# A change to a kernel

A Trainium2 kernel in Tile. Each change is traced through the code before it is run; then its result is given, and at the end why.

## The inputs

From the reference program:

~~~python
D_MODEL = 1024
BATCH = 1
SEQ = 256
DEPTH = 2
D_MIX = D_MODEL
HEAD_DIM = 64
A_HEADS = 6
A_DIM = A_HEADS * HEAD_DIM
IDX_HEADS = 4
IDX_DIM = 64
TOPK_MAX = 256
Q_BLOCK = 128
B_HEADS = 6
B_DK = 64
B_DV = 64
B_DIM = B_HEADS * B_DV
HGRN_CHUNK = 64
C_GROUPS = 4
C_DIM = D_MIX - A_DIM - B_DIM
C_GROUP_DIM = C_DIM // C_GROUPS
C_CHUNK = 128
ROPE_THETA = 10000.0
F_DENSE = 2816
N_EXPERTS = 8
TOP_K = 2
F_EXPERT = 3584
N_DENSE = (DEPTH + 1) // 2
N_MOE = DEPTH // 2
EPS = 1e-6
IN_WIDTHS = (A_DIM, HEAD_DIM, HEAD_DIM, IDX_HEADS * IDX_DIM, IDX_DIM, IDX_HEADS, B_HEADS * B_DK, B_HEADS * B_DK, B_HEADS * B_DV, B_HEADS * B_DV, 2 * C_DIM)
IN_DIM = sum(IN_WIDTHS)
kernel_name = "hybrid_dsa_hgrn2_gmlp_moe_block"
_drawn_inputs = setup_inputs
def setup_inputs(seed: int = 0) -> dict:
    key = jax.random.key(seed)
    ks = jax.random.split(key, 24)
    nrm = lambda k, shape, s: jax.random.normal(k, shape, jnp.float32) * s
    x = nrm(ks[0], (BATCH, SEQ, D_MODEL), 1.0)
    c = nrm(ks[1], (BATCH, D_MODEL), 1.0)
    offsets = jax.random.randint(ks[2], (BATCH, 1), 0, 4096, dtype=jnp.int32)
    positions = offsets + jnp.arange(SEQ, dtype=jnp.int32)[None, :]
    return {
        "x": x,
        "c": c,
        "positions": positions,
        "w_ada": nrm(ks[3], (DEPTH, D_MODEL, 6 * D_MODEL), 0.5 * D_MODEL ** -0.5),
        "b_ada": nrm(ks[4], (DEPTH, 6 * D_MODEL), 0.02),
        "g_norm_mix": 1.0 + nrm(ks[5], (DEPTH, D_MODEL), 0.02),
        "g_norm_ffn": 1.0 + nrm(ks[6], (DEPTH, D_MODEL), 0.02),
        "w_in": nrm(ks[7], (DEPTH, D_MODEL, IN_DIM), D_MODEL ** -0.5),
        "w_out": nrm(ks[8], (DEPTH, D_MIX, D_MODEL), D_MIX ** -0.5),
        "hgrn_lb_logits": nrm(ks[9], (DEPTH, B_HEADS * B_DK), 0.5),
        "hgrn_out_norm": 1.0 + nrm(ks[10], (DEPTH, B_DV), 0.02),
        "gmlp_vnorm_g": 1.0 + nrm(ks[11], (DEPTH, C_DIM), 0.02),
        "gmlp_vnorm_b": nrm(ks[12], (DEPTH, C_DIM), 0.02),
        "gmlp_w_s": nrm(ks[13], (DEPTH, C_GROUPS, C_CHUNK, C_CHUNK), C_CHUNK ** -0.5),
        "gmlp_b_s": 1.0 + nrm(ks[14], (DEPTH, C_GROUPS, C_CHUNK), 0.02),
        "ffn_w_gate": nrm(ks[15], (N_DENSE, D_MODEL, F_DENSE), D_MODEL ** -0.5),
        "ffn_w_up": nrm(ks[16], (N_DENSE, D_MODEL, F_DENSE), D_MODEL ** -0.5),
        "ffn_w_down": nrm(ks[17], (N_DENSE, F_DENSE, D_MODEL), F_DENSE ** -0.5),
        "moe_w_router": nrm(ks[18], (N_MOE, D_MODEL, N_EXPERTS), D_MODEL ** -0.5),
        "moe_w_gate": nrm(ks[19], (N_MOE, N_EXPERTS, D_MODEL, F_EXPERT), D_MODEL ** -0.5),
        "moe_w_up": nrm(ks[20], (N_MOE, N_EXPERTS, D_MODEL, F_EXPERT), D_MODEL ** -0.5),
        "moe_w_down": nrm(ks[21], (N_MOE, N_EXPERTS, F_EXPERT, D_MODEL), F_EXPERT ** -0.5),
        "g_final": 1.0 + nrm(ks[22], (D_MODEL,), 0.02),
    }
def setup_inputs(seed=0):
    import zlib
    import numpy as np
    out = dict(_drawn_inputs(seed))
    spreads = {}
    factors = {'g_norm_mix': 3.318,
     'g_norm_ffn': 3.084,
     'hgrn_out_norm': 7.275,
     'gmlp_vnorm_g': 8.0,
     'gmlp_vnorm_b': 23.982,
     'gmlp_b_s': 8.0,
     'g_final': 8.046}
    for name, (base, spread) in spreads.items():
        noise = np.random.default_rng([zlib.crc32(name.encode()), seed]).standard_normal(out[name].shape)
        drawn = base * np.exp(spread * noise) if base else spread * noise
        out[name] = __import__('jax').numpy.asarray(drawn.astype(out[name].dtype))
    for name, factor in factors.items():
        out[name] = (out[name] * factor).astype(out[name].dtype)
    return out
~~~

## The kernel

This version passes the check below. Parts that the changes do not touch are left out, as marked.

~~~python
import math
from contextlib import ExitStack
import concourse.bass as bass
import concourse.tile as tile
from concourse import mybir
from concourse._compat import with_exitstack
F32 = mybir.dt.float32
F32R = mybir.dt.float32r
BF16 = mybir.dt.bfloat16
I32 = mybir.dt.int32
U32 = mybir.dt.uint32
AF = mybir.ActivationFunctionType
OP = mybir.AluOpType
AX = mybir.AxisListType
PSUM = bass.MemoryType.PSUM
P = 128
S = 256
D = 1024
KC = D // P
NL = 2
F_DENSE = 2816
F_EXP = 3584
NE = 8
# ... lines 24 to 29 left out
GROUPS = "bf bg bq iq tb aq cu cv".split()
C_ID, C_TRI, C_ONE, C_IOTA = (P * i for i in range(4))
C_MEAN = 4 * P
C_I8 = C_MEAN + 1
C_HALF = C_I8 + NE
C_FRQ = C_HALF + 1
C_SGN = C_FRQ + 1
C_W = C_SGN + 1
F_SW32, F_SW64, F_INV, F_TRIL = (P * i for i in range(4))
F_RST = 4 * P
F_BLK = F_RST + S
F_W = F_BLK + 2
NEG = -1.0e30
ORDER = ["bf bg bq iq ada ada tb ada aq cu cv ada", "bf iq bq tb aq cu bg cv"]
# ... lines 44 to 51 stand in the diff
TWO_PI_A = 6.28125
TWO_PI_B = 0.0019350051879882812
TWO_PI_C = 2.0 * math.pi - TWO_PI_A - TWO_PI_B
@with_exitstack
def trunk(ctx: ExitStack, tc: tile.TileContext, I, out):
    nc = tc.nc
    V, A, G, T = nc.vector, nc.scalar, nc.gpsimd, nc.tensor
    base = ctx.enter_context(tc.tile_pool(name="base", bufs=1))
# ... lines 60 to 67 stand in the diff
    ps = ctx.enter_context(tc.tile_pool(name="ps", bufs=1, space=PSUM))
    def ph(name, w=512):
        return ps.tile([P, 512], F32, tag="ph", name=name, bufs=2)[:, :w]
    def pt(name, w=512):
        return ps.tile([P, 512], F32, tag="pt", name=name, bufs=2)[:, :w]
    def pb(name, w=512):
        return ps.tile([P, 512], F32, tag="pb", name=name, bufs=3)[:, :w]
    def pc(name, w=512):
        return ps.tile([P, 512], F32, tag="pc", name=name, bufs=1)[:, :w]
    late1 = hold.tile([P, 4096], F32, tag="late1", name="late1")
    late2 = hold.tile([P, 4096], F32, tag="late2", name="late2")
    def three(t, i, n=3):
        return t[:, i * S:(i + n) * S].rearrange("p (a s) -> p a s", a=n)
    qz_ = late1[:, :6 * S].rearrange("p (a e s) -> p a e s", a=3, e=2)
    hx_ = [three(late1, 6), three(late1, 9)]
    hb_ = three(late1, 12)
    cos_ = late1[:, 15 * S:]
    R_ = three(late2, 0, 6)
    lg_ = three(late2, 6, 6)
    vb_ = late2[:, 12 * S:15 * S].rearrange("p (t c) -> p t c", t=2)
    kB_ = late2[:, 15 * S:]
    def load_raw(src, name, cuts=1):
        n = 1
        for s in src.shape[1:]:
            n *= s
        t = rawp.tile([P, 4096], F32, tag="raw", name=name)
        v = t[:, :n]
        if len(src.shape) == 3:
            src = src.rearrange("p k n -> p (k n)")
        n //= cuts
        for i in range(cuts):
            nc.sync.dma_start(v[:, i * n:(i + 1) * n], src[:, i * n:(i + 1) * n])
        return v
    def late(ins):
        tc.keep_in_program_order(ins)
    def split(v, name, pin=False):
        n = v.shape[1]
        hi = wp.tile([P, 1024], F32R, tag="whi", name="h_" + name)[:, :n]
        lo = wp.tile([P, 1024], F32R, tag="wlo", name="l_" + name)[:, :n]
        A.copy(hi, v)
        x = V.tensor_tensor(lo, v, hi.bitcast(F32), op=OP.subtract)
        if pin:
            late(x)
        return hi, lo
    def mm3(o, a, b, first, last):
        T.matmul(o, a[0], b[0], start=first, stop=False)
        T.matmul(o, a[1], b[0], start=False, stop=False)
        T.matmul(o, a[0], b[1], start=False, stop=last)
    condb = fbase.tile([P, D], F32, name="condb")
    nc.sync.dma_start(condb, I["c"].to_broadcast([P, D]))
    bada = fbase.tile([P, NL, 48], F32, name="bada")
    A.dma_start(bada, I["b_ada"])
    gn = base.tile([P, 2 * NL + 1, KC], F32, name="gn")
    A.dma_start(gn, I["gn"])
    cst = base.tile([P, C_W], F32, name="cst")
    G.dma_start(cst, I["cst"])
    csf = fbase.tile([P, F_W], F32, name="csf")
    xT = base.tile([P, KC, S], F32, name="xT")
    A.dma_start(xT, I["xT"])
    posi = fp.tile([P, S], I32, tag="rz", name="posi", bufs=2)
    G.dma_start(posi, I["pos"].to_broadcast([P, S]))
    lbl = fbase.tile([P, NL, 3], F32, name="lbl")
    G.dma_start(lbl, I["lbl"])
    lmask = fbase.tile([P, len(FINE), 64], I32, name="lmask")
    gv = fbase.tile([P, NL, 2, 2], F32, name="gv")
    onorm = fbase.tile([P, NL], F32, name="onorm")
    wr = fbase.tile([P, KC, NE], F32, name="wr")
# ... lines 135 to 143 stand in the diff
    A.activation(condb, condb, AF.Silu)
    mods = [[(base if l else fbase).tile([P, KC], F32, name=f"mod{l}_{i}") for i in range(6)] for l in range(NL)]
    def ada(l, j):
        w = load_raw(I["w_ada"][l, j], f"ada{l}_{j}", 4 if l == 0 and j < 4 else 1)
        i, c = j // 2, 4 * (j % 2)
        m = mods[l][i]
        for q in range(4):
            sc = w[:, q * D:(q + 1) * D]
            V.tensor_tensor_reduce(sc, sc, condb, scale=1.0, scalar=0.0,
                                   op0=OP.mult, op1=OP.add, accum_out=m[:, c + q:c + q + 1])
        V.tensor_tensor(m[:, c:c + 4], m[:, c:c + 4], bada[:, l, 4 * j:4 * j + 4], op=OP.add)
    def ada_steps(l, j):
        w = load_raw(I["w_ada"][l, j], f"ada{l}_{j}")
# ... lines 157 to 159 left out
        for q in range(4):
            sc = w[:, q * D:(q + 1) * D]
            x = V.tensor_tensor_reduce(sc, sc, condb, scale=1.0, scalar=0.0,
                                       op0=OP.mult, op1=OP.add, accum_out=m[:, c + q:c + q + 1])
            late(x)
            if q < 3:
                yield
        V.tensor_tensor(m[:, c:c + 4], m[:, c:c + 4], bada[:, l, 4 * j:4 * j + 4], op=OP.add)
    def mod(l, i):
        return mods[l][i]
    class Norm:
        def __init__(self, name, bank=pc, tmp=None, direct=False):
            self.name, self.n, self.bank, self.route, self.direct = name, 0, bank, None, direct
            self.tmp = tmp or (lambda k: sml.tile([P, S], F32, tag="sq", name=f"sq{name}{k}", bufs=2))
        def mean(self, v, first, last):
            for t in range(2):
                T.matmul(self.acc[:, t:t + 1], v[:, t * P:(t + 1) * P], cst[:, C_MEAN:C_MEAN + 1],
                         start=first and t == 0, stop=last, skip_group_check=True)
        def square(self, k):
            first, last = self.n == 0, self.n == KC - 1
            if first:
                self.acc = self.bank("ms" + self.name)
            if first and not self.direct:
                s_ = self.sum = sml.tile([P, S], F32, tag="sqs", name="sqs" + self.name, bufs=1)
            else:
                s_ = self.tmp(k)
            A.activation(s_, xT[:, k], AF.Square)
            if self.direct:
                self.mean(s_, first, last)
            elif not first:
                V.tensor_tensor(self.sum, self.sum, s_, op=OP.add)
            if self.route is not None:
                for t in range(2):
                    T.matmul(self.acc[:, 8 + 8 * t:16 + 8 * t], xT[:, k, t * P:(t + 1) * P], self.route[:, k],
                             start=first and t == 0, stop=last, skip_group_check=True)
            if last and not self.direct:
                self.mean(self.sum, self.route is None, True)
            self.n += 1
        def rsqrt(self):
            return rsqrt(self.acc[:, 0:2], 2, self.name)
        def factor(self):
            y = self.rsqrt()
            rb = pb("rb" + self.name, S)
            for t in range(2):
                T.matmul(rb[:, t * P:(t + 1) * P], y[:, t:t + 1].to_broadcast([P, P]), ident, start=True, stop=True)
            return rb
    def norm_mod(norm, gain, sc, sh, name):
        rb = norm.factor()
        tc.no_sync_barrier()
        am = sml.tile([P, KC], F32, tag="am", name="am" + name)
        V.scalar_tensor_tensor(am, sc, 1.0, gain, op0=OP.add, op1=OP.mult)
        both = hold.tile([P, 2, KC, S], F32R, tag="hold", name="h" + name)
        hi, lo = both[:, 0], both[:, 1]
# ... lines 213 to 222 left out
        ang = sml.tile([P, S], F32, tag="sq", name="ang", bufs=2)
        n = sml.tile([P, S], F32, tag="sq", name="angn", bufs=2)
# ... lines 225 to 227 left out
        V.tensor_scalar(n, n, MAGIC, None, op0=OP.subtract)
# ... lines 229 to 233 left out
        A.activation(ct, ang, AF.Sin, scale=0.5)
        V.tensor_tensor(ct, ct, ct, op=OP.mult)
# ... lines 236 to 256 left out
    chosen, gated = set(), set()
    def tick(n=1):
        for _ in range(n):
# ... lines 260 to 267 left out
    early = {}
    def first_piece(w, ncol, name):
        early[name] = split(w[:, :D // ncol * ncol], f"{name}0")
    def pieces(w, ncol, name):
        kk = D // ncol
        for k in range(KC):
            if k % kk == 0:
                if k:
                    tick()
                piece = early.pop(name, None) or split(w[:, k * ncol:min(k + kk, KC) * ncol], f"{name}{k}")
            yield tuple(x[:, (k % kk) * ncol:(k % kk + 1) * ncol] for x in piece)
        tick()
    def proj_feat(w, h, ncol, name, put, late=False):
        bk = [pb(f"{name}p{c}") for c in range((ncol + S - 1) // S)]
        os = [bk[c // 2][:, (c % 2) * S:(c % 2) * S + S] for c in range(ncol // P)]
        rounds = (((0, 0), (1, 0)), ((0, 1),)) if late else (((0, 0), (1, 0), (0, 1)),)
        wks = pieces(w, ncol, name)
        for n, ij in enumerate(rounds):
# ... lines 286 to 290 left out
            for k, wk in enumerate(wks):
                for c, o in enumerate(os):
                    x, y = tuple(x[:, c * P:(c + 1) * P] for x in wk), (h[0][:, k], h[1][:, k])
                    for i, j in ij:
                        T.matmul(o, x[i], y[j], start=k + i + j + c % 2 == 0, stop=k == KC - 1 and j == 1,
                                 skip_group_check=True)
        for c, o in enumerate(os):
            put(c, o)
    def proj_tok(w, h, ncol, name, put):
        os = [pb(f"{name}p{t}", ncol) for t in range(2)]
# ... lines 301 to 327 left out
        for g2 in range(2):
# ... lines 329 to 340 left out
    def hgrn(l, qz, kkT, lf, at, vtok, sg, done):
# ... lines 342 to 357 left out
        V.tensor_tensor(bk, b, bk, op=OP.subtract)
# ... lines 359 to 422 left out
        for hp in range(3):
            o = bk[hp // 2][:, (hp % 2) * S:(hp % 2) * S + S]
            for e in range(2):
                rows = slice(64 * e, 64 * e + 64)
# ... lines 427 to 431 left out
            sq = sml.tile([P, S], F32, tag="sq", name=f"hsq{l}_{hp}", bufs=2)
# ... lines 433 to 438 left out
            rb = ph(f"hr{l}_{hp}", S)
# ... lines 440 to 446 left out
    def topk(l, R, kB, iws, bias):
        scores = {}
        for t in (1, 0):
# ... lines 450 to 452 left out
            for e in range(2):
                o = pt(f"ix{l}_{t}{e}").rearrange("p (a s) -> p a s", a=2)[:, :, :n]
                rows = slice(64 * e, 64 * e + 64)
# ... lines 456 to 459 left out
            sc = bias[t][:, :n]
# ... lines 461 to 475 left out
        def close(t):
            sc = scores[t]
# ... lines 478 to 488 left out
    def attend(l, t, R, kB, vtok, bias, oa):
# ... lines 490 to 499 left out
        sm = sml.tile([P, 6], F32, tag="sm", name=f"sm{l}_{t}")
        for e in range(2):
            hs = slice(3 * e, 3 * e + 3)
            rows = slice(64 * e, 64 * e + 64)
# ... lines 504 to 526 left out
        for e in range(2):
            rows = slice(64 * e, 64 * e + 64)
# ... lines 529 to 542 left out
    def mixers(l, h, adas, norm, nxt):
# ... lines 544 to 558 left out
        sg = fp.tile([P, 3, S], F32, tag="sg", name=f"sg{l}")
# ... lines 560 to 562 left out
        at = fp.tile([P, 2, 6, P], F32, tag="at", name=f"at{l}")
# ... lines 564 to 568 left out
        bias = [fp.tile([P, S], F32, tag="score", name=f"sc{l}_{t}", bufs=2) for t in range(2)]
# ... lines 570 to 596 left out
        def put_q(c, o):
            for e in range(2):
                rows = slice(64 * e, 64 * e + 64)
# ... lines 600 to 636 left out
        rest = [(j, ada_steps(l, j)) for j in adas]
# ... lines 638 to 642 left out
        def parts(ks, src, tags):
# ... lines 644 to 683 left out
    def accumulate(l, acc, mix, w, k):
# ... lines 685 to 689 left out
        for m in range(KC):
            o = acc[m % 4][:, (m // 4) * S:(m // 4) * S + S]
            sl = slice(m * P, m * P + P)
# ... lines 693 to 695 left out
    def add_gated(k, o, gate):
        V.scalar_tensor_tensor(xT[:, k], o, gate[:, k:k + 1], xT[:, k], op0=OP.mult, op1=OP.add)
# ... lines 698 to 702 left out
    def dense_ffn(h, gate, adas, norm, nxt):
        acc = [(ph, ph, pt, pt)[i](f"fa{i}") for i in range(4)]
        nf = F_DENSE // P
        def up(f):
# ... lines 707 to 728 left out
            ah = fp.tile([P, S], F32R, tag="score", name=f"fah{f}", bufs=2)
            al = sml.tile([P, S], F32R, tag="sq", name=f"fal{f}", bufs=2)
# ... lines 731 to 733 left out
        def down(f, w, ah, al):
            dn = split(w[:, 2 * D:3 * D], f"f{f}_2")
            for m in range(KC):
                o = acc[m % 4][:, (m // 4) * S:(m // 4) * S + S]
                sl = slice(m * P, m * P + P)
                first = f == 0 and m < 4
                T.matmul(o, dn[0][:, sl], ah, start=first, stop=False, skip_group_check=True)
                T.matmul(o, dn[1][:, sl], ah, start=False, stop=False, skip_group_check=True)
                T.matmul(o, dn[0][:, sl], al, start=False, stop=f == nf - 1, skip_group_check=True)
        prev = None
        na = len(adas)
        for f in range(nf):
# ... lines 746 to 748 left out
            prev = cur
# ... lines 750 to 752 left out
        down(nf - 1, *prev)
        for m in range(KC):
            add_gated(m, acc[m % 4][:, (m // 4) * S:(m // 4) * S + S], gate)
            norm.square(m)
    rt = {}
    def to_tokens(k):
        f, q = divmod(k, 4)
# ... lines 760 to 762 left out
        if q == 0:
            for t in range(2):
                rt["tok"][f, t] = ((ph, pt), (pt, pb))[f][t](f"ht{t}{f}")
        v = rt["v"][k // 6][:, k % 6]
        A.activation(v, xT[:, k], AF.Copy, scale=rt["am"][:, k:k + 1])
        for t in range(2):
            T.transpose(rt["tok"][f, t][:, q * P:(q + 1) * P], v[:, t * P:(t + 1) * P], ident)
    def warm(n, v):
        for _ in range(n):
            late(T.matmul(rt["idle"], ident, v, start=True, stop=True))
    def first_moe(norm):
        am = rt["am"] = base.tile([P, KC], F32, name="amr")
        V.scalar_tensor_tensor(am, mod(1, 4), 1.0, gn[:, 3], op0=OP.add, op1=OP.mult)
        o = pt("rsh", NE)
        v = fbase.tile([P, KC, NE], F32, name="rshk")
        V.tensor_tensor(v, wr, mod(1, 3).unsqueeze(2).to_broadcast([P, KC, NE]), op=OP.mult)
        u = fbase.tile([P, NE], F32, name="rshs")
        V.tensor_reduce(u, v.rearrange("p k e -> p e k"), axis=AX.X, op=OP.add)
        T.matmul(o, ones, u, start=True, stop=True)
        sh = rt["shift"] = base.tile([P, NE], F32, name="rshift")
        V.tensor_copy(sh, o)
# ... lines 784 to 805 stand in the diff
            for i in range(cuts):
                nc.sync.dma_start(t[:, i * n:(i + 1) * n], src[:, i * n:(i + 1) * n])
            return t
        weights = {}
        last = [(NE - 1, NB - 1, n) for n in "gud"] + [(NE - 1, NB - 2, "d")]
        def block(e, fb, n):
            if (e, fb, n) in weights:
                return weights.pop((e, fb, n))
# ... lines 814 to 822 stand in the diff
        lgs = mp.tile([P, 2, NE], F32, name="lgs")
        for t in range(2):
# ... lines 825 to 834 stand in the diff
        m8 = mp.tile([P, 2, 8], F32, name="rm8")
        ix = mp.tile([P, 2, 8], U32, name="rix")
        ixf = mp.tile([P, 2, 2], F32, name="rixf")
        wt = mp.tile([P, 2, 2], F32, name="rwt")
        oh = mp.tile([P, 2, NE], F32, name="roh")
        both = mp.tile([P, 2, NE], F32, name="rboth")
        i8 = cst[:, C_I8:C_I8 + NE]
        for t in range(2):
            V.max(m8[:, t], lgs[:, t])
            V.max_index(ix[:, t], m8[:, t], lgs[:, t])
        V.tensor_copy(ixf, ix[:, :, 0:2])
        i8b = i8.unsqueeze(1).to_broadcast([P, 2, NE])
        V.tensor_tensor(mask, i8b, ixf[:, :, 0:1].to_broadcast([P, 2, NE]), op=OP.is_equal)
        V.tensor_tensor(oh, i8b, ixf[:, :, 1:2].to_broadcast([P, 2, NE]), op=OP.is_equal)
        V.tensor_tensor(both, mask, oh, op=OP.add)
        pos = pc("pos", 2 * NE).rearrange("p (t e) -> p t e", t=2)
        tri = cst[:, C_TRI:C_TRI + P]
        T.matmul(pos[:, 0], tri, both[:, 0], start=True, stop=True)
        T.matmul(pos[:, 1], tri, both[:, 1], start=True, stop=False)
# ... lines 854 to 871 stand in the diff
        most = mp.tile([P, 1], F32, name="most")
        mosti = mp.tile([P, 1], I32, name="mosti")
        def gates():
            V.tensor_scalar(wt[:, :, 0], wt[:, :, 1], 1.0, None, op0=OP.add)
            V.reciprocal(wt[:, :, 0], wt[:, :, 0])
            V.tensor_tensor(wt[:, :, 1], wt[:, :, 1], wt[:, :, 0], op=OP.mult)
            for t in range(2):
                V.tensor_scalar(gate[:, t], mask[:, t], wt[:, t, 0:1], None, op0=OP.mult)
                V.scalar_tensor_tensor(gate[:, t], oh[:, t], wt[:, t, 1:2], gate[:, t], op0=OP.mult, op1=OP.add)
            n = pb("counts", NE)
            T.matmul(n, ones, both[:, 0], start=True, stop=False)
# ... lines 883 to 982 stand in the diff
        todo = []
        prev = None
# ... lines 985 to 1068 stand in the diff
    for k in range(KC):
        norm.square(k)
    for j in range(4):
        ada(0, j)
    for i, n in enumerate(ORDER[0].split()[:2]):
        g = GROUPS.index(n)
        win[0, g] = load_raw(I[f"w_in{g}"][0], f"win0_{g}", 4 if i == 0 else 1)
    for t, n in ((csf, "csf"), (lmask, "lmask"), (gv, "gv"), (onorm, "onorm"), (wr, "wr")):
        nc.sync.dma_start(t, I[n])
    for l in range(NL):
        h = norm_mod(norm, gn[:, l], mod(l, 1), mod(l, 0), f"m{l}")
        norm = Norm(f"f{l}", ph)
        mixers(l, h, list(range(4, 10)) if l == 0 else list(range(ADA1, 12)), norm,
               (lambda: [w_ffn(f) for f in range(2)]) if l == 0 else ahead_moe)
        if l == 0:
            h = norm_mod(norm, gn[:, 2 + l], mod(l, 4), mod(l, 3), f"f{l}")
            norm = Norm("m1", direct=True)
            dense_ffn(h, mod(l, 5), [(0, 10), (0, 11)] + [(1, j) for j in range(ADA1)], norm, lambda: ahead(1))
    front.close()
    moe(norm)
def constants():
# ... lines 1090 to 1094 left out
    c[:, C_MEAN] = 1.0 / D
# ... lines 1096 to 1098 left out
    c[:, C_I8:C_I8 + NE] = np.arange(NE)
# ... lines 1100 to 1115 left out
def layout(x, c, positions, w_ada, b_ada, g_norm_mix, g_norm_ffn, w_in, w_out, hgrn_lb_logits, hgrn_out_norm,
# ... lines 1117 to 1122 left out
    a["xT"] = ac(x[0].T.reshape(KC, P, S).transpose(1, 0, 2))
    a["c"] = ac(c)
    a["pos"] = ac(positions.reshape(1, S))
    a["w_ada"] = ac(w_ada.reshape(NL, D, 12, 4, P).transpose(0, 2, 4, 3, 1).reshape(NL, 12, P, 4 * D))
    a["b_ada"] = ac(b_ada.reshape(NL, 48, P).transpose(2, 0, 1))
    g = np.concatenate([g_norm_mix, g_norm_ffn, g_final[None]])
    a["gn"] = ac(g.reshape(2 * NL + 1, KC, P).transpose(2, 0, 1))
    a["lbl"] = ac(hgrn_lb_logits.reshape(NL, 3, P).transpose(2, 0, 1))
# ... lines 1131 to 1134 left out
    for i, gr in enumerate(groups):
        w = np.concatenate(gr, 2)
        a[f"w_in{i}"] = ac(w.reshape(NL, KC, P, -1).transpose(0, 2, 1, 3))
    w = w_out.reshape(NL, KC, P, D)[:, [3, 4, 5, 6, 7, 0, 1, 2]]
    a["w_out"] = ac(w.reshape(NL, 2, 4, P, D).transpose(0, 1, 3, 2, 4).reshape(NL, 2, P, 4096))
    a["gv"] = ac(np.stack([gmlp_vnorm_g, gmlp_vnorm_b], 1).reshape(NL, 2, 2, P).transpose(3, 0, 1, 2))
    a["gbs"] = ac(gmlp_b_s.reshape(NL, 4, 1, P))
    a["gw"] = ac(gmlp_w_s.transpose(0, 3, 1, 2))
    nf = F_DENSE // P
    fg, fu = (w[0].reshape(KC, P, nf, P).transpose(2, 1, 0, 3).reshape(nf, P, D) for w in (ffn_w_gate, ffn_w_up))
    a["ffn"] = ac(np.concatenate([fg, fu, ffn_w_down[0].reshape(nf, P, D)], 2))
    a["wr"] = ac(moe_w_router[0].reshape(KC, P, NE).transpose(1, 0, 2))
    nb = F_EXP // 512
    for n, w in (("mg", moe_w_gate), ("mu", moe_w_up)):
        a[n] = ac(w[0].reshape(NE, KC, P, nb, 512).transpose(0, 3, 2, 1, 4))
    a["md"] = ac(moe_w_down[0].reshape(NE, nb, 4, P, D).transpose(0, 1, 3, 2, 4))
    return a
def kernel(**inputs):
    import numpy as _np
    import concourse.bacc as _bacc
# ... lines 1155 to 1166 stand in the diff
~~~

## The check

Each version is built for the chip and then run in the instruction-level simulator with its race detector on. The run must end, and the outputs must be finite and agree with the reference within bounds. A version can fail by a data race, a semaphore race, a deadlock, NaN or inf, wrong values, a read of memory that it has not written, or a refusal by the build. The simulator fills memory that was never written with NaN and refuses most reads of bytes that still belong to an earlier tile. Tile gives a tile its slot at its first write; tiles of one tag take their slots in the order in which the code first writes them, while other ready work may be reordered; a deadlock over slots is found when the kernel is built. The race detector takes semaphore waits and drains, with what follows from them, as order. Queue order serves between TensorE's matmuls and transposes, except in the row-tile case below; on another engine it does not order a compute instruction's write after an earlier compute instruction's read, whatever the distance. It also counts as data races, when nothing orders them, two engines on one PSUM bank and 32-partition quadrant, reads included; two matmuls from different row tiles of one tiling mode into one bank and quadrant; and two Pool instructions in which different Q7 cores both read or both write the same 16 partitions, the cores being counted from each operand's start partition. A wait on an engine's compute instruction covers its earlier compute instructions. Most reads of SBUF or PSUM bytes last written under another tensor's name are refused, padding included.

## Change 1, to the kernel above

~~~diff
--- before.py
+++ after.py
@@ -44,8 +44,8 @@
 AHEAD = 3
 ADA1 = 11
 PRIORITY = {"hgrn": 60}
-SPARE = (7, 15)
-CYCLE = "raw hold late1 raw raw late2 raw".split()
+CYCLE = "raw hold late1 raw raw late2 raw sp0 sp1 sp2".split()
+CAP = 96
 NEXT = 4
 SENT = -3.0e38
 MAGIC = 12582912.0
@@ -60,8 +60,8 @@
     rawp = ctx.enter_context(tc.tile_pool(name="rawp", bufs=4))
     hold = ctx.enter_context(tc.tile_pool(name="hold", bufs=1))
     tiny = ctx.enter_context(tc.tile_pool(name="tiny", bufs=2))
-    wp = ctx.enter_context(tc.tile_pool(name="wp", bufs=4))
     front = ctx.enter_context(ExitStack())
+    wp = front.enter_context(tc.tile_pool(name="wp", bufs=4))
     fbase = front.enter_context(tc.tile_pool(name="fbase", bufs=1))
     fp = front.enter_context(tc.tile_pool(name="fp", bufs=1))
     sml = front.enter_context(tc.tile_pool(name="sml", bufs=2))
@@ -135,9 +135,9 @@
     ident = cst[:, C_ID:C_ID + P]
     ones = cst[:, C_ONE:C_ONE + P]
     iota = cst[:, C_IOTA:C_IOTA + P]
-    def rsqrt(x, n, name):
-        a = tiny.tile([P, n], F32, tag=f"rs_a{n}", name="rsa" + name)
-        y = tiny.tile([P, n], F32, tag=f"rs_y{n}", name="rsy" + name)
+    def rsqrt(x, n, name, pool=tiny):
+        a = pool.tile([P, n], F32, tag=f"rs_a{n}", name="rsa" + name)
+        y = pool.tile([P, n], F32, tag=f"rs_y{n}", name="rsy" + name)
         V.tensor_scalar(a, x, EPS, None, op0=OP.add)
         G.tensor_tensor(y, a, cst[:, C_HALF:C_HALF + 1].to_broadcast([P, n]), op=OP.pow)
         return y
@@ -784,22 +784,17 @@
         norm.route = sml.tile([P, KC, NE], F32, name="rw", bufs=1)
         V.tensor_tensor(norm.route, wr, am.unsqueeze(2).to_broadcast([P, KC, NE]), op=OP.mult)
     def ahead_moe():
-        w = load_raw(I["mg"][0, 0], "mg0_0")
-        early["w"] = w
-        early["g0_0_0"] = split(w[:, :1024], "g0_0_0")
+        early["w"] = load_raw(I["mg"][0, 0], "mg0_0")
     def moe(norm):
         NB = F_EXP // 512
         mst = ctx.enter_context(ExitStack())
         mp = mst.enter_context(tc.tile_pool(name="mp", bufs=1, reuse_waits="tile"))
         loads = []
         def load(src, name, cuts=1):
-            n = len(loads)
+            tag = CYCLE[len(loads) % len(CYCLE)]
             loads.append(name)
-            if n in SPARE:
-                t = mp.tile([P, 4096], F32, tag="spare", name=name)
-            else:
-                tag = CYCLE[(n - sum(x < n for x in SPARE)) % len(CYCLE)]
-                t = (rawp if tag == "raw" else hold).tile([P, 4096], F32, tag=tag, name=name)
+            pool = rawp if tag == "raw" else mp if tag[:2] == "sp" else hold
+            t = pool.tile([P, 4096], F32, tag=tag, name=name)
             if len(src.shape) == 3:
                 src = src.rearrange("p k n -> p (k n)")
             n = 4096 // cuts
@@ -814,9 +809,8 @@
             return load(I["m" + n][e, fb], f"m{n}{e}_{fb}", 4 if (e, fb, n) in last else 1)
         weights[0, 0, "g"] = early.pop("w")
         loads.append("mg0_0")
-        for x in "u0 g1 u1 d0 g2 u2 d1".split():
+        for x in "u0 g1 u1 d0 g2 u2 d1 g3 u3".split():
             weights[0, int(x[1]), x[0]] = block(0, int(x[1]), x[0])
-        perm = {}
         rt["idle"] = pb("idle", P)
         warm(WARM, norm.sum[:, :P])
         y = norm.rsqrt()
@@ -825,10 +819,10 @@
             V.scalar_tensor_tensor(lgs[:, t], norm.acc[:, 8 + 8 * t:16 + 8 * t], y[:, t:t + 1], rt["shift"],
                                    op0=OP.mult, op1=OP.add)
         tc.no_sync_barrier()
-        def select(e, first, name):
-            s = mp.tile([P, 2, P], F32R, tag="sel", name="sel" + name)
+        def select(at, e, n, name):
+            s = mp.tile([P, 2, P], F32, tag="sel", name="sel" + name, bufs=2)[:, :, :n]
             for t in range(2):
-                V.tensor_scalar(s[:, t], iota, float(first), posm[:, t, e:e + 1], op0=OP.add, op1=OP.is_equal)
+                V.tensor_scalar(s[:, t], iota[:, :n], at[:, t, e:e + 1], None, op0=OP.is_equal)
             return s
         mask = mp.tile([P, 2, NE], F32, name="mask")
         gate = mp.tile([P, 2, NE], F32, name="gate")
@@ -854,18 +848,17 @@
         T.matmul(pos[:, 1], ones, both[:, 0], start=False, stop=True)
         posm = mp.tile([P, 2, NE], F32, name="posm")
         V.tensor_scalar(posm, both, -4096.0, 4096.0, op0=OP.mult, op1=OP.add)
-        hth = mp.tile([P, 2, D], F32R, name="hth")
-        htl = mp.tile([P, 2, D], F32R, name="htl")
+        ht = mp.tile([P, 2, D], F32, name="ht")
         for f in range(2):
             for t in range(2):
                 o, sl = rt["tok"][f, t], slice(512 * f, 512 * f + 512)
-                A.activation(hth[:, t, sl], o, AF.Copy, scale=y[:, t:t + 1])
-                x = V.scalar_tensor_tensor(htl[:, t, sl], o, y[:, t:t + 1], hth[:, t, sl].bitcast(F32),
-                                           op0=OP.mult, op1=OP.subtract)
-                late(x)
+                if f == 0 or t == 0:
+                    A.activation(ht[:, t, sl], o, AF.Copy, scale=y[:, t:t + 1])
+                else:
+                    V.tensor_scalar(ht[:, t, sl], o, y[:, t:t + 1], None, op0=OP.mult)
             if f == 0:
                 V.tensor_tensor(posm, posm, pos[:, 0:2], op=OP.add)
-                first = select(0, 0, "e0")
+                first = select(posm, 0, CAP, "e0")
         V.tensor_tensor(wt[:, :, 1], m8[:, :, 1], m8[:, :, 0], op=OP.subtract)
         A.activation(wt[:, :, 1], wt[:, :, 1], AF.Exp)
         A.preload_act_table_set("silu_and_others")
@@ -883,100 +876,151 @@
             T.matmul(n, ones, both[:, 1], start=False, stop=True)
             V.tensor_reduce(most, n, axis=AX.X, op=OP.max)
             V.tensor_copy(mosti, most)
+        g5m = mp.tile([P, 512], F32, name="g5m")
+        g5x = mp.tile([P, S], F32, name="g5x")
+        grow = mp.tile([P, D], F32, name="grow")
+        xtok = mp.tile([P, 2, D], F32, name="xtok")
+        def rows(o, col, n, w):
+            k = 0
+            for j in range(n):
+                ps_ = slice(j * P // n, (j + 1) * P // n)
+                for i in range(w // P):
+                    T.matmul(o[ps_, i * P:(i + 1) * P], col[:, k:k + 1].to_broadcast([P, P // n]), ident,
+                             start=True, stop=True, skip_group_check=True)
+                    k += 1
+        def row_steps():
+            def gated():
+                o = pc("g5")
+                rows(o, mod(1, 5), 2, 512)
+                A.copy(g5m, o)
+                o = pb("g5x", S)
+                rows(o, mod(1, 5), 4, S)
+                V.tensor_copy(g5x, o)
+            def final(f):
+                o = pc(f"gf{f}")
+                rows(o, gn[:, 4, 4 * f:4 * f + 4], 1, 512)
+                A.copy(grow[:, f * 512:f * 512 + 512], o)
+            def tokens(t):
+                for f in range(2):
+                    o = (pc, pb)[f](f"xt{t}{f}")
+                    for q in range(4):
+                        T.transpose(o[:, q * P:(q + 1) * P], xT[:, 4 * f + q, t * P:(t + 1) * P], ident)
+                    (A.copy, V.tensor_copy)[f](xtok[:, t, f * 512:f * 512 + 512], o)
+            return [gated, lambda: tokens(0), lambda: tokens(1), lambda: final(0), lambda: final(1)]
         def gather4(s, f, name, bank=pc):
-            o = bank(f"ga{name}_{f}")
+            n = s.shape[2]
+            o = bank(f"ga{name}_{f}", 4 * n)
             for q in range(4):
-                k, n = 4 * f + q, 0
+                k = 4 * f + q
                 for t in range(2):
-                    for part in (hth, htl):
-                        T.matmul(o[:, q * P:(q + 1) * P], part[:, t, k * P:(k + 1) * P], s[:, t],
-                                 start=n == 0, stop=n == 3)
-                        n += 1
+                    T.matmul(o[:, q * n:(q + 1) * n], ht[:, t, k * P:(k + 1) * P], s[:, t], start=t == 0, stop=t == 1)
             return o.rearrange("p (k s) -> p k s", k=4)
-        def slot_gate(s, e, name):
-            o = pc("sg" + name, 1)
+        def gated_sel(at, e, n, first, name):
+            s = mp.tile([P, 2, P], F32, tag="selg", name="selg" + name, bufs=2)
+            r = P // n
+            i = iota[:, first:first + n]
+            if r > 1:
+                i = i.unsqueeze(1).to_broadcast([P, r, n])
             for t in range(2):
-                T.matmul(o, s[:, t].bitcast(F32), gate[:, t, e:e + 1], start=t == 0, stop=t == 1)
-            g = mp.tile([P, 1], F32, tag="sgate" + name[0], name="sgs" + name, bufs=4)
-            V.tensor_copy(g, o)
+                v = s[:, t].rearrange("p (r n) -> p r n", r=r) if r > 1 else s[:, t]
+                V.tensor_scalar(v, i, at[:, t, e:e + 1], gate[:, t, e:e + 1], op0=OP.is_equal, op1=OP.mult)
+            return s
+        def scatter_mat(ss, name):
+            o = pc("sm" + name, len(ss) * S)
+            for i, s in enumerate(ss):
+                for t in range(2):
+                    T.transpose(o[:, i * S + t * P:i * S + (t + 1) * P], s[:, t], ident)
+            g = mp.tile([P, 2, S], F32, tag="scat" + name[0], name="scat" + name)[:, :len(ss)]
+            A.copy(g.rearrange("p a s -> p (a s)"), o)
             return g
-        def scatter_mat(s, name):
-            o = pc("sm" + name, S)
-            for t in range(2):
-                T.transpose(o[:, t * P:(t + 1) * P], s[:, t].bitcast(F32), ident)
-            g = (mp.tile([P, S], F32R, tag="scat", name="scat" + name) if name[0] == "e" else
-                 mp.tile([P, 512], F32R, tag="atl", name="scat" + name, bufs=2)[:, :S])
-            A.copy(g, o)
-            return g
-        def scatter2(y, g, f, name, bank=pc, norm=None):
-            o = bank(f"sc{name}_{f}")
-            for i in range(2):
-                m = 2 * f + i
-                for n in range(2):
-                    T.matmul(o[:, i * S:(i + 1) * S], y[:, n, m * P:(m + 1) * P], g, start=n == 0, stop=n == 1)
-            for i in range(2):
-                add_gated(2 * f + i, o[:, i * S:(i + 1) * S], mod(1, 5))
-                if norm:
-                    norm.square(2 * f + i)
+        def add_tok(t, f, o):
+            x = xtok[:, t, f * 512:f * 512 + 512]
+            V.tensor_tensor(x, x, o, op=OP.add)
+        def scatter(ys, g, t, name):
+            ym, yx = ys
+            os = [(pc, pb)[f](f"sc{name}{t}{f}") for f in range(2)]
+            ts = slice(t * P, t * P + P)
+            for f in range(2):
+                r = slice(64 * f, 64 * f + 64)
+                T.matmul(os[f], g[r, 0, ts], ym[r], start=True, stop=False, skip_group_check=True)
+            for n, j in enumerate((0, 2, 1, 3)):
+                r = slice(32 * j, 32 * j + 32)
+                T.matmul(os[j // 2][:, (j % 2) * S:(j % 2) * S + S], g[r, 1, ts], yx[r],
+                         start=False, stop=n > 1, skip_group_check=True)
+            for f in range(2):
+                add_tok(t, f, os[f])
         sels, hgs = {}, {}
         def gather_steps(e):
             def start():
-                sels[e] = select(e, 0, f"e{e}") if e else first
-                if e % 2:
-                    if not perm:
-                        perm["t"] = mp.tile([P, 4096], F32R, tag="spare", name="perm")
-                    hgs[e] = tuple(perm["t"][:, i:i + 1024].rearrange("p (k s) -> p k s", k=KC) for i in (2048, 3072))
-                else:
-                    hgs[e] = (mp.tile([P, KC, P], F32R, tag="hgh", name=f"hgh{e}"),
-                              mp.tile([P, KC, P], F32R, tag="hgl", name=f"hgl{e}"))
+                sels[e] = select(posm, e, CAP, f"e{e}") if e else first
+                hgs[e] = mp.tile([P, KC, CAP], F32, tag="hg", name=f"hg{e}", bufs=2)
             def half(f):
                 o = gather4(sels[e], f, f"e{e}", pc if e else pb)
                 for q in range(4):
                     k = 4 * f + q
                     sh = mod(1, 3)[:, k:k + 1]
-                    A.activation(hgs[e][0][:, k], o[:, q], AF.Identity, bias=sh)
-                    V.scalar_tensor_tensor(hgs[e][1][:, k], o[:, q], sh, hgs[e][0][:, k].bitcast(F32),
-                                           op0=OP.add, op1=OP.subtract)
+                    if q % 2:
+                        V.tensor_scalar(hgs[e][:, k], o[:, q], sh, None, op0=OP.add)
+                    else:
+                        A.activation(hgs[e][:, k], o[:, q], AF.Identity, bias=sh)
             return [start, lambda: half(0), lambda: half(1)]
+        def half(w, hg, name, bank):
+            o = bank("p" + name, S)
+            for k in range(KC):
+                for j in range(2):
+                    T.matmul(o[64 * j:64 * j + 64], hg[:, k, :64], w[:, k * 512 + j * S:k * 512 + j * S + S],
+                             start=k == 0, stop=k == KC - 1, skip_group_check=True)
+            return o
+        def rest(wg, wu, hg, name):
+            o = ph("r" + name, S)
+            for k in range(KC):
+                for j in range(4):
+                    w = (wu, wg)[j // 2]
+                    c = k * 512 + (j % 2) * S
+                    T.matmul(o[32 * j:32 * j + 32], hg[:, k, 64:CAP], w[:, c:c + S],
+                             start=k == 0, stop=k == KC - 1, skip_group_check=True)
+            return o
         def act(pg, pu, name):
-            a = mp.tile([P, 512], F32, tag="mact", name="a" + name, bufs=1)
+            a = mp.tile([P, S], F32, tag="mact", name="a" + name, bufs=2)
             A.activation(a, pg, AF.Silu)
             V.tensor_tensor(a, a, pu, op=OP.mult)
             return a
-        def half(w, hg, name, bank):
-            o = bank("p" + name)
-            for k in range(KC):
-                if k % 2 == 0:
-                    piece = early.pop(f"{name}_{k}", None) or split(w[:, k * 512:(k + 2) * 512], f"{name}_{k}")
-                hi, lo = (x[:, (k % 2) * 512:(k % 2) * 512 + 512] for x in piece)
-                mm3(o, (hg[0][:, k], hg[1][:, k]), (hi, lo), k == 0, k == KC - 1)
-            return o
-        def act_t(a, name):
-            o = pb("t" + name)
-            for c in range(4):
+        def act_rest(o, name):
+            a = mp.tile([P, S], F32, tag="ract", name="ar" + name, bufs=2)[:64]
+            A.activation(a, o[64:], AF.Silu)
+            V.tensor_tensor(a, a, o[:64], op=OP.mult)
+            return a
+        def act_t(a, ar, name):
+            o = pt("t" + name, 384)
+            for c in range(2):
                 T.transpose(o[:, c * P:(c + 1) * P], a[:, c * P:(c + 1) * P], ident)
-            ah = mp.tile([P, 512], F32R, tag="ath", name="ath" + name, bufs=2)
-            al = mp.tile([P, 512], F32R, tag="atl", name="atl" + name, bufs=2)
-            A.copy(ah, o)
-            V.tensor_tensor(al, o, ah.bitcast(F32), op=OP.subtract)
-            return ah, al
-        def down(e, fb, at, dn):
+            for c in range(2):
+                T.transpose(o[:, S + c * 64:S + c * 64 + 64], ar[:, c * P:(c + 1) * P], ident[:64, :64])
+            at = mp.tile([P, 384], F32, tag="at", name="at" + name, bufs=2)
+            A.copy(at, o)
+            return at
+        def down(e, fb, at, dn, dx):
             w = block(e, fb, "d")
-            for c in range(4):
-                hi, lo = split(w[:, c * D:(c + 1) * D], f"d{e}_{fb}_{c}")
-                sl = slice(c * P, c * P + P)
-                for f in range(2):
-                    ws = slice(f * 512, f * 512 + 512)
-                    mm3(dn[f], (at[0][:, sl], at[1][:, sl]), (hi[:, ws], lo[:, ws]),
-                        fb == 0 and c == 0, fb == NB - 1 and c == 3)
-        def finish(dn, g, name):
-            y = perm["t"][:, :2048].rearrange("p (a d) -> p a d", a=2)
-            for f in range(2):
-                sl = slice(f * 512, f * 512 + 512)
-                A.activation(y[:, 0, sl], dn[f], AF.Copy, scale=g)
-                V.scalar_tensor_tensor(y[:, 1, sl], dn[f], g, y[:, 0, sl].bitcast(F32),
-                                       op0=OP.mult, op1=OP.subtract)
-            return y
+            for part in range(2):
+                for i in range(4):
+                    j, c = divmod(i, 2)
+                    first, end = fb == 0 and i == 0, fb == NB - 1 and i == 3
+                    if part == 0:
+                        for f in range(2):
+                            T.matmul(dn[64 * f:64 * f + 64], at[:, c * P + j * 64:c * P + j * 64 + 64],
+                                     w[:, i * D + f * 512:i * D + f * 512 + 512], start=first, stop=end,
+                                     skip_group_check=True)
+                    else:
+                        for q in range(4):
+                            T.matmul(dx[32 * q:32 * q + 32], at[:, S + c * 64 + j * 32:S + c * 64 + j * 32 + 32],
+                                     w[:, i * D + q * S:i * D + q * S + S], start=first, stop=end,
+                                     skip_group_check=True)
+        def finish(dn, dx, name):
+            ym = mp.tile([P, 512], F32, tag="ym", name="ym" + name)
+            yx = mp.tile([P, S], F32, tag="yx", name="yx" + name)
+            V.tensor_tensor(ym, dn, g5m, op=OP.mult)
+            V.tensor_tensor(yx, dx, g5x, op=OP.mult)
+            return ym, yx
         for step in gather_steps(0):
             with tc.high_priority(offset=100):
                 step()
@@ -985,84 +1029,103 @@
         for b in range(NE * NB + 1):
             e, fb = divmod(b, NB)
             if b < NE * NB:
+                if b == 1:
+                    todo += row_steps()
                 if fb == NEXT and e + 1 < NE:
                     todo += gather_steps(e + 1)
                 if fb == 0:
                     hg = hgs[e]
-                    if e:
-                        sg = slot_gate(sels[e], e, f"e{e}")
-                pg = half(block(e, fb, "g"), hg, f"g{e}_{fb}", ph)
+                wg = block(e, fb, "g")
+                pg = half(wg, hg, f"g{e}_{fb}", ph)
             if prev:
-                at = act_t(prev[2], f"{prev[0]}_{prev[1]}")
+                at = act_t(prev[2], prev[3], f"{prev[0]}_{prev[1]}")
             if b < NE * NB:
-                pu = half(block(e, fb, "u"), hg, f"u{e}_{fb}", pt)
+                wu = block(e, fb, "u")
+                pu = half(wu, hg, f"u{e}_{fb}", pt)
                 a = act(pg, pu, f"{e}_{fb}")
+                ar = act_rest(rest(wg, wu, hg, f"{e}_{fb}"), f"{e}_{fb}")
                 if not b:
                     gates()
-                    sg = slot_gate(sels[e], e, f"e{e}")
             if prev:
                 if fb == NEXT:
-                    sm = scatter_mat(sels[e], f"e{e}")
+                    sm = scatter_mat([gated_sel(posm, e, 64, 0, f"m{e}"), gated_sel(posm, e, 32, 64, f"x{e}")], f"e{e}")
                 if prev[1] == 0:
-                    dn = [pb(f"dn{prev[0]}_{f}") for f in range(2)]
-                down(prev[0], prev[1], at, dn)
+                    dn, dx = pb(f"dn{prev[0]}"), pb(f"dx{prev[0]}", S)
+                down(prev[0], prev[1], at, dn, dx)
                 if prev[1] == NB - 1 and prev[0] < NE - 1:
-                    y = finish(dn, prev[3], f"e{prev[0]}")
-                    todo = [lambda f=f, y=y, sm=sm, n=prev[0]: scatter2(y, sm, f, f"e{n}")
-                            for f in range(4)] + todo
+                    y = finish(dn, dx, f"e{prev[0]}")
+                    todo = [lambda t=t, y=y, sm=sm, n=prev[0]: scatter(y, sm, t, f"e{n}") for t in range(2)] + todo
             if todo:
                 todo.pop(0)()
             if b < NE * NB:
-                prev = (e, fb, a, sg)
+                prev = (e, fb, a, ar)
         rv = nc.values_load(mosti[0:1, 0:1], min_val=0, max_val=S)
-        with tc.If(rv > P):
-            overflow(select, gather4, slot_gate, scatter_mat, scatter2, act, finish, mp)
-        y = finish(dn, prev[3], f"e{NE - 1}")
-        sq = rawp.tile([P, 4096], F32, tag="raw", name="sqfin")
-        norm = Norm("fin", pb, lambda k: sq[:, k * S:(k + 1) * S], True)
-        for f in range(4):
-            scatter2(y, sm, f, f"e{NE - 1}", (ph, pt)[f % 2], norm)
-        rb = norm.factor()
+        with tc.If(rv > CAP):
+            overflow(CAP, select, gather4, gated_sel, scatter_mat, add_tok, rows, posm, mp)
+            with tc.If(rv > CAP + P):
+                overflow(CAP + P, select, gather4, gated_sel, scatter_mat, add_tok, rows, posm, mp)
+        y = finish(dn, dx, f"e{NE - 1}")
+        ss = mp.tile([P, 2], F32, name="ss")
         fo = rawp.tile([P, 4096], F32, tag="raw", name="fo")
-        for k in range(KC):
-            o = fo[:, k * S:(k + 1) * S]
-            V.scalar_tensor_tensor(o, xT[:, k], gn[:, 4, k:k + 1], rb, op0=OP.mult, op1=OP.mult)
-            nc.sync.dma_start(out[:, k], o)
+        for t in range(2):
+            scatter(y, sm, t, f"e{NE - 1}")
+            x, o = xtok[:, t], fo[:, t * D:(t + 1) * D]
+            A.activation(o, x, AF.Square, scale=1.0 / 32, accum_out=ss[:, t:t + 1])
+            r = rsqrt(ss[:, t:t + 1], 1, f"fin{t}", mp)
+            for f in range(2):
+                sl = slice(f * 512, f * 512 + 512)
+                V.scalar_tensor_tensor(o[:, sl], x[:, sl], r, grow[:, sl], op0=OP.mult, op1=OP.mult)
+                nc.sync.dma_start(out[t, :, sl], o[:, sl])
         mst.close()
-    def overflow(select, gather4, slot_gate, scatter_mat, scatter2, act, finish, mp):
+    def overflow(first, select, gather4, gated_sel, scatter_mat, add_tok, rows, posm, mp):
+        pm = mp.tile([P, 2, NE], F32, tag="pmo", name=f"pmo{first}")
+        room = mp.tile([P, 4096], F32, tag="sp0", name=f"room{first}")
+        V.tensor_scalar(pm, posm, float(-first), None, op0=OP.add)
+        g5, hg, y = (room[:, i * D:(i + 1) * D] for i in range(3))
+        hg = hg.rearrange("p (k s) -> p k s", k=KC)
+        a, at = (room[:, 3 * D + i * 512:3 * D + i * 512 + 512] for i in range(2))
+        for f in range(2):
+            o = ph(f"g5o{first}_{f}")
+            rows(o, mod(1, 5)[:, 4 * f:4 * f + 4], 1, 512)
+            A.copy(g5[:, f * 512:f * 512 + 512], o)
         for e in range(NE):
-            s = select(e, P, f"o{e}")
-            hg = mp.tile([P, KC, P], F32, tag="hgh", name=f"ohg{e}")
+            n = f"o{first}_{e}"
+            s = select(pm, e, P, n)
             for f in range(2):
-                o = gather4(s, f, f"o{e}")
+                o = gather4(s, f, n)
                 for q in range(4):
                     k = 4 * f + q
                     A.activation(hg[:, k], o[:, q], AF.Identity, bias=mod(1, 3)[:, k:k + 1])
-            g, sm = slot_gate(s, e, f"o{e}"), scatter_mat(s, f"o{e}")
-            dn = [bank(f"odn{e}") for bank in (ph, pt)]
+            sm = scatter_mat([gated_sel(pm, e, P, 0, n)], n)
+            dn = [bank("dn" + n) for bank in (ph, pt)]
             for fb in range(F_EXP // 512):
-                name = f"o{e}_{fb}"
+                name = f"{n}_{fb}"
                 v = []
-                for n, src, bank in (("g", I["mg"], ph), ("u", I["mu"], pt)):
-                    w = load_raw(src[e, fb], f"m{n}{name}")
-                    o = bank(f"p{n}{name}")
+                for m, src, bank in (("g", I["mg"], ph), ("u", I["mu"], pt)):
+                    w = load_raw(src[e, fb], f"m{m}{name}")
+                    o = bank(f"p{m}{name}")
                     for k in range(KC):
                         T.matmul(o, hg[:, k], w[:, k * 512:(k + 1) * 512], start=k == 0, stop=k == KC - 1)
                     v.append(o)
-                a = act(v[0], v[1], name)
+                A.activation(a, v[0], AF.Silu)
+                V.tensor_tensor(a, a, v[1], op=OP.mult)
                 o = pc("t" + name)
                 for c in range(4):
                     T.transpose(o[:, c * P:(c + 1) * P], a[:, c * P:(c + 1) * P], ident)
-                at = mp.tile([P, 512], F32, tag="ath", name="ath" + name, bufs=2)
                 A.copy(at, o)
                 w = load_raw(I["md"][e, fb], f"md{name}")
                 for c in range(4):
                     for f in range(2):
                         T.matmul(dn[f], at[:, c * P:(c + 1) * P], w[:, c * D + f * 512:c * D + f * 512 + 512],
                                  start=fb == 0 and c == 0, stop=fb == F_EXP // 512 - 1 and c == 3)
-            y = finish(dn, g, f"o{e}")
-            for f in range(4):
-                scatter2(y, sm, f, f"o{e}")
+            for f in range(2):
+                sl = slice(f * 512, f * 512 + 512)
+                V.tensor_tensor(y[:, sl], dn[f], g5[:, sl], op=OP.mult)
+            for t in range(2):
+                for f in range(2):
+                    o = pc(f"sc{n}{t}{f}")
+                    T.matmul(o, sm[:, 0, t * P:(t + 1) * P], y[:, f * 512:f * 512 + 512], start=True, stop=True)
+                    add_tok(t, f, o)
     ropet["t"] = rope_tables()
     lower_bounds()
     norm = Norm("m0")
@@ -1155,12 +1218,12 @@
     import concourse.tile as _tile
     from concourse.bass_utils import run_bass_kernel_spmd as _run
     arrays = layout(**{k: _np.asarray(v) for k, v in inputs.items()})
-    nc = _bacc.Bacc("TRN2", target_bir_lowering=False, num_devices=1)
+    nc = _bacc.Bacc("TRN2", target_bir_lowering=False, num_devices=1, dynamic_dma_scratch_size=4096)
     args = {k: nc.dram_tensor(f"in_{k}_dram", v.shape, mybir.dt.from_np(v.dtype), kind="ExternalInput").ap()
             for k, v in arrays.items()}
-    out = nc.dram_tensor("out_0_dram", (P, KC, S), F32, kind="ExternalOutput").ap()
+    out = nc.dram_tensor("out_0_dram", (2, P, D), F32, kind="ExternalOutput").ap()
     with _tile.TileContext(nc, schedule_with_timeline_sim=True) as tc:
         trunk(tc, args, out)
     r = _run(nc, [{f"in_{k}_dram": v for k, v in arrays.items()}], core_ids=[0])
     o = r.results[0]["out_0_dram"]
-    return _np.ascontiguousarray(o.transpose(2, 1, 0)).reshape(1, S, D)
+    return _np.ascontiguousarray(o).reshape(1, S, D)
~~~

### Trace

1. The diff, hunk by hunk.
 - Constants: `SPARE` goes, `CYCLE` gains sp0 to sp2, and `CAP = 96`.
 - `wp` moves under `front`.
 - `rsqrt` takes a pool.
 - `ahead_moe` no longer splits early.
 - `load` uses rawp, hold or mp tags. Prefetch adds g3 and u3.
 - `select` is fp32, n wide, tag sel with 2 bufs.
 - `ht` replaces hth and htl.
 - New: `g5m`, `g5x`, `grow`, `xtok`, `rows`, `row_steps`, `gated_sel`, and `scatter` into pc and pb banks.
 - `gather_steps` uses tag hg, 2 bufs, [P, 8, 96].
 - `half`, `rest`, `act_rest`, `act_t`, `down` and `finish` are tiled by columns.
 - The main loop, the overflow branch, the final norm, a smaller DMA scratch and the out shape change.

2. Is the column packing of `half` and `rest` consistent? `half` puts slots 0-63 of f-columns 0-255 on partitions 0-63 and of f-columns 256-511 on partitions 64-127. Each j starts its own group in its own two quadrants. The Trainium skill's PSUM page says that groups in different quadrants of one bank are independent, so the two starts do not clear each other. `rest` has j=0,1 from wu on partitions 0-63 and j=2,3 from wg on 64-127. `act_rest` applies Silu to `o[64:]`, which is the gate, and multiplies by `o[:64]`, which is up. The pairing is right.

3. Does `down` pick matching rows? For i=3, `j, c` = 1, 1. The down chunk holds f = 384-511, and `at[:, c*P + j*64 ...]` starts at column 192: f = j·256 + c·128 = 384. For the rest, S + 64 + 32 = 352, 32 columns, ending at 384, the tile width. Chunks and slots match.

4. Do the pb slots (3) suffice? dn and dx hold two from b=1 to b=7. `g5x` and the f=1 half of each `tokens` take the third in turn, each evacuated by its own copy. At b=7 `finish` frees dn and dx before expert 1 takes new ones. No cycle follows from these lines.

5. Weights: `loads` has mg0_0 first, then u0 takes index 1, "hold". Nine more names follow the order in which blocks are used, except d2, which is loaded on demand. `xtok` is written by `tokens(0)` and `tokens(1)` at b=2 and b=3, before the first `add_tok` at b=7. `g5m` and `g5x` are written at b=1 and read by `finish` at b=7. Those reads follow their writers. The full space of mp is not formed here.

6. Is each expert's `hg` written before its first read? One task is popped per trip: `todo.pop(0)()`. NB = 3584/512 = 7, and `todo` starts empty.
 - b=0: empty; `gather_steps(0)` was run in full beforehand, so hgs[0] is ready.
 - b=1: `todo += row_steps()` adds five: gated, tokens 0, tokens 1, final 0, final 1. gated is popped.
 - b=2: tokens 0. b=3: tokens 1.
 - b=4: fb == NEXT, so start, half(0) and half(1) of expert 1 are added behind final 0 and final 1. final 0 is popped.
 - b=5: final 1. b=6: `start`, which only does `hgs[1] = mp.tile(...)` and the `select`.

7. b=7: e=1, fb=0. `hg = hgs[e]` finds the tile that b=6 named, so Python raises no KeyError. Then `pg = half(wg, hg, ...)` issues matmuls with `hg[:, k, :64]` as the stationary operand. The only writers of hg1 are the `A.activation(hgs[e][:, k] ...)` and `V.tensor_scalar(hgs[e][:, k] ...)` in half(0) and half(1), still in `todo`. Later in b=7 `finish` puts two scatters in front: `todo = [scatter 0, scatter 1] + todo`. So half(0) runs at b=9 and half(1) at b=10. Trips 7 to 9 read hg1 before it is written in whole.

8. Could something else order the write first? Tile takes dependencies from the order in which instructions are traced. A read traced before any write has no producer to wait on, so reordering does not supply one. The tile is a fresh name in tag hg with two slots, the other being hg0, so no earlier data stands in it under that name either. In the code before, three gather steps at b=4, 5, 6 fitted exactly, because nothing stood in front of them. The five row steps take b=4 and b=5.

9. Middle trip, b=11: e=1, fb=4. By then scatter 0 and 1 went at b=7, 8 and the halves at b=9, 10, so the queue is empty and `gather_steps(2)` runs at b=11, 12, 13. Expert 2 starts at b=14 with a written tile. Only expert 1 is starved, and that on every run.

10. `scatter` has its own question: are its matmuls from different row tiles ordered? The loop `for n, j in enumerate((0, 2, 1, 3))` puts j=0 (rows 0-31) and j=1 (rows 32-63) both into `os[0]`, with all 128 output partitions. These are 32-row tiles of one mode in the same bank and quadrants, at different columns. Only the j=2 matmul stands between, and no wait. The skill's PSUM page says that different row tiles cannot access one bank at the same time and that software must synchronise them, and queue order does not count across row tiles. This is a PSUM race, first traced at the end of b=7, after the matmuls of step 7.

11. The tail: `accum_out=ss` is written before `rsqrt(ss[:, t:t+1], 1, ...)`; `fo` is written by the Square and then overwritten per half. `grow` was filled by final 0 and 1 at b=4, 5. Tile tracks these tiles. In `overflow`, `room` takes tag sp0 and writes its parts before reading them.

12. Weighing. Two faults stand. The read of hg1 with no earlier write is certain, and comes first in program order, at the first matmuls of b=7. The row-tile collision in `scatter` comes later in that trip. Forecast: the version fails on a read of a tile that has not been written, with the PSUM race as the second candidate should the report come from there.

Verdict before the run: it reads memory that it has not written, or goes out of bounds (chance of passing: 3 in 100).

### Result

The version read memory that it had not written, or went out of bounds.

~~~text
RuntimeError: Attempt to read data for sbuf tensor hg1_6544 (id: 715) accessed memory that's potentially conflicting with
  - xg0_5503 (line 761, id: 643)
~~~

## Trying a fix

Steps 6 and 7 found it. `hg1_6544` is expert 1's gather tile, read at b=7 before either `half` step writes it; `xg0_5503` (line 761, id 643) is the earlier tile whose bytes it takes. With one pop per trip, the gather steps must precede `final 0` and `final 1`, which nothing needs before the tail.

~~~diff
--- before.py
+++ after.py
@@ -1033,5 +1033,5 @@
                     todo += row_steps()
                 if fb == NEXT and e + 1 < NE:
-                    todo += gather_steps(e + 1)
+                    todo = gather_steps(e + 1) + todo
                 if fb == 0:
                     hg = hgs[e]
~~~

Expert 1's three gather steps now run at b=4, 5 and 6, so `hg1` is complete before b=7. The scatters follow at b=7 and 8, the final rows at b=9 and 10, and the queue is empty at b=11. No tile is added. The main risk is step 10's fault, which the first hid: `scatter` sends row tiles 0-31 and 32-63 into one bank without a wait. That makes a race report more likely than a pass. Chance of passing: 35 in 100.

The patched version failed with a data race.

~~~text
PsumBankConflict: PSUM bank conflict (core 0): PE WRITE(sce000_6673) and the earlier PE WRITE(sce000_6673) both use PSUM bank 0, partitions 0-31, and nothing orders them: the earlier instruction is PE instruction #4154 and engine PE is only synchronized with PE instructions through #4149. PSUM collision: two Tensor Engine matmuls from different row tiles (stationary operands at SBUF partitions 0 and 32, tiling mode 32x128) write the same PSUM bank quadrant (partitions 0-127 and 0-127) without ordering. The PE array runs different row tiles of one tiling mode concurrently; on trn2 this is NRT error 1004 (PSUM_COLLISION) at 4 or more fp32 columns per matmul and silently wrong sums at 1-2 columns. Order the two with a semaphore wait, or put them on different banks. (neuron-cc's scheduler fences such pairs, in a pass concourse does not run; Tile serializes the accesses to each PSUM bank.)
[cut]
~~~

### A second try, on top of the first

The first fault is gone: expert 1's gather passes, and step 10's hidden fault shows. `sce000_6673` is `os[0]` of expert 0, t=0, f=0, in PSUM bank 0. In `scatter`, j=0 (earlier, #4154) and j=1 read stationary rows at partitions 0 and 32 in mode 32x128 and write that bank. PE has been waited for only through #4149, and j=2 between them waits for nothing; j=2 and j=3 repeat this in `os[1]`. Different columns do not separate them. The message asks for a wait or another bank. Giving j=1 and j=3 short-lived `ph` and `pt` tiles keeps one 32-row tile per bank and needs no SBUF; a second add sums them. The message is cut after its advice.

~~~diff
--- before.py
+++ after.py
@@ -940,14 +940,17 @@
             ym, yx = ys
             os = [(pc, pb)[f](f"sc{name}{t}{f}") for f in range(2)]
+            ex = [(ph, pt)[f](f"sx{name}{t}{f}", S) for f in range(2)]
             ts = slice(t * P, t * P + P)
             for f in range(2):
                 r = slice(64 * f, 64 * f + 64)
                 T.matmul(os[f], g[r, 0, ts], ym[r], start=True, stop=False, skip_group_check=True)
-            for n, j in enumerate((0, 2, 1, 3)):
+            for j in (0, 2, 1, 3):
                 r = slice(32 * j, 32 * j + 32)
-                T.matmul(os[j // 2][:, (j % 2) * S:(j % 2) * S + S], g[r, 1, ts], yx[r],
-                         start=False, stop=n > 1, skip_group_check=True)
+                o = ex[j // 2] if j % 2 else os[j // 2][:, :S]
+                T.matmul(o, g[r, 1, ts], yx[r], start=j % 2 == 1, stop=True, skip_group_check=True)
             for f in range(2):
                 add_tok(t, f, os[f])
+                x = xtok[:, t, f * 512 + S:f * 512 + 512]
+                V.tensor_tensor(x, x, ex[f], op=OP.add)
         sels, hgs = {}, {}
         def gather_steps(e):
~~~

Row tiles 0, 32, 64 and 96 now write four separate banks, and the 64-row matmul sharing a bank with j=0 or j=2 starts at the same partition. Both `ph` tiles and both `pt` tiles of a trip already have their readers issued when `scatter` runs, so two slots per tag should not deadlock. SBUF use is unchanged and sums differ only in order. A later fault in the tail stays possible, but a pass is likelier. Chance of passing: 77 in 100.

The patched version passed the check.

The patched version passes; it was not run on a chip. It cures both faults and adds no order beyond need. The second run shows the queue reorder clearing the first fault, and the last run the four-bank scatter; neither run shows that `overflow` is sound. Given up: one accumulation for j=1 and j=3, which now costs two more adds per scatter and `ph` and `pt` slots. No other printed place needs the mend.

## Why change 1 failed

Two rules decide the case.

A tile has to be written by an instruction traced before its reader. With one pop per trip, `todo` is a schedule: a task behind too many others comes out after the trip that reads its tile. That order comes from the code; the refusal of another tile's bytes comes from the check. In the earlier kernel nothing stood in front of the three gather steps at b=4, 5 and 6. A chip would be harmed: the traced program computes expert 1 from bytes it has not written.

Matmuls from different row tiles of one tiling mode that write the same PSUM bank and 32-partition quadrant need a wait or an explicit drain between them, because the array may run them at the same time; putting them in separate banks or quadrants also serves. The rule is the chip's, given on the Trainium skill's PSUM page, and the check applies it. Queue order does not serve there, and neither disjoint columns nor a matmul to another bank between the two helps. The earlier `scatter2` was safe because each of its matmuls used all 128 rows.

The trace in hindsight. The forecast was right. Steps 6 and 7 decided the first fault by running the queue, and step 10 the second: its row-tile collision, hidden in the first run, was reported once expert 1's tile was written in time.

Step 7, "Trips 7 to 9 read hg1 before it is written in whole": trips 7 to 10, since `half(1)` is popped at the end of b=10, after that trip's matmuls.

Step 5, "Nine more names follow": eight follow u0; nine counts u0 itself. "except d2" is no exception: d2 is next after u3 in use, and every later block is likewise on demand.

Step 5 left the mp space open; the build got past it, and the patched version adds no SBUF tile.

To carry over. When a change adds tasks to a queue that drains at a fixed rate per trip, list trip by trip what is popped, and check that each tile's writing task comes out before the trip whose instructions read that tile. When it slices a contraction by rows, list which row tiles write each PSUM bank and quadrant, and where two differ in one tiling mode, look for a wait or an explicit drain between them.
